# A change to a kernel

A Trainium2 kernel in Tile. Each change is traced through the code before it is run; then its result is given, and at the end why.

## The inputs

From the reference program:

~~~python
D_MODEL = 1024
BATCH = 1
SEQ = 1024
DEPTH = 1
HEAD_DIM = 64
POOL_WIDTH = D_MODEL // 4
POOL_WINDOWS = (2, 4, 8, 16)
POOL_GROUPS = len(POOL_WINDOWS)
POOL_GROUP_DIM = POOL_WIDTH // POOL_GROUPS
ATTN_WIDTH = D_MODEL - POOL_WIDTH
ATTN_HEADS = ATTN_WIDTH // HEAD_DIM
DILATION_CFG = ((128, 1), (512, 4), (2048, 16))
N_DIL = len(DILATION_CFG)
HEADS_PER_DIL = ATTN_HEADS // N_DIL
ATTN_OUT_WIDTH = HEADS_PER_DIL * HEAD_DIM
IN_PROJ_WIDTH = POOL_WIDTH + 3 * ATTN_WIDTH
OUT_PROJ_WIDTH = POOL_WIDTH + ATTN_OUT_WIDTH
ROT_DIM = HEAD_DIM // 4
ROPE_THETA = 500000.0
D_FF = 11 * D_MODEL // 4
CONV_WIDTH = 3
BLOCK = 128
NORM_EPS = 1e-6
N_MOD = 6
kernel_name = "hybrid_pool_dilated_attn_convffn_block"
_drawn_inputs = setup_inputs
def setup_inputs(seed: int = 0) -> dict:
    key = jax.random.key(seed)
    ks = jax.random.split(key, 20)
    f32 = jnp.float32
    nrm = lambda k, shape, s: jax.random.normal(k, shape, f32) * s
    L = DEPTH
    return {
        "x": nrm(ks[0], (BATCH, SEQ, D_MODEL), 1.0),
        "c": nrm(ks[1], (BATCH, D_MODEL), 1.0),
        "positions": jnp.broadcast_to(jnp.arange(SEQ, dtype=jnp.int32), (BATCH, SEQ)),
        "w_ada": nrm(ks[2], (L, D_MODEL, N_MOD * D_MODEL), D_MODEL ** -0.5),
        "b_ada": nrm(ks[3], (L, N_MOD * D_MODEL), 0.02),
        "g_pre_mix": 1.0 + nrm(ks[4], (L, D_MODEL), 0.05),
        "g_post_mix": 1.0 + nrm(ks[5], (L, D_MODEL), 0.05),
        "g_pre_ffn": 1.0 + nrm(ks[6], (L, D_MODEL), 0.05),
        "g_post_ffn": 1.0 + nrm(ks[7], (L, D_MODEL), 0.05),
        "w_in": nrm(ks[8], (L, D_MODEL, IN_PROJ_WIDTH), D_MODEL ** -0.5),
        "w_pool": nrm(ks[9], (L, POOL_GROUPS, POOL_GROUP_DIM, POOL_GROUP_DIM), POOL_GROUP_DIM ** -0.5),
        "b_pool": nrm(ks[10], (L, POOL_GROUPS, POOL_GROUP_DIM), 0.02),
        "pool_scale": 1.0 + nrm(ks[11], (L, POOL_WIDTH), 0.05),
        "w_out": nrm(ks[12], (L, OUT_PROJ_WIDTH, D_MODEL), OUT_PROJ_WIDTH ** -0.5),
        "w_up": nrm(ks[13], (L, D_MODEL, 2 * D_FF), D_MODEL ** -0.5),
        "conv_w": nrm(ks[14], (L, CONV_WIDTH, D_FF), CONV_WIDTH ** -0.5),
        "conv_b": nrm(ks[15], (L, D_FF), 0.02),
        "w_down": nrm(ks[16], (L, D_FF, D_MODEL), D_FF ** -0.5),
    }
def setup_inputs(seed=0):
    import zlib
    import numpy as np
    out = dict(_drawn_inputs(seed))
    spreads = {}
    factors = {'b_pool': 5.37, 'conv_b': 7.711}
    for name, (base, spread) in spreads.items():
        noise = np.random.default_rng([zlib.crc32(name.encode()), seed]).standard_normal(out[name].shape)
        drawn = base * np.exp(spread * noise) if base else spread * noise
        out[name] = __import__('jax').numpy.asarray(drawn.astype(out[name].dtype))
    for name, factor in factors.items():
        out[name] = (out[name] * factor).astype(out[name].dtype)
    return out
~~~

## The kernel

This version passes the check below. Parts that the changes do not touch are left out, as marked.

~~~python
from contextlib import ExitStack
import numpy as np
import concourse.bass as bass
import concourse.tile as tile
from concourse import mybir
from concourse._compat import with_exitstack
F32 = mybir.dt.float32
F32R = mybir.dt.float32r
I32 = mybir.dt.int32
AF = mybir.ActivationFunctionType
ALU = mybir.AluOpType
P = 128
S = 1024
D = 1024
NT = S // P
NK = D // P
DFF = 2816
NC_FF = DFF // P
# ... lines 19 to 25 left out
def _two_pi_parts():
    rest, parts = 2.0 * np.pi, []
    for _ in range(4):
        e = np.floor(np.log2(rest)) - 7
        c = np.floor(rest / 2.0**e) * 2.0**e
        parts.append(float(c))
        rest -= c
    parts.append(float(np.float32(rest)))
    return parts
COLS = {}
def _layout():
    at = 0
    for name, n in (
        ("g_pre_mix", 8), ("g_post_mix", 8), ("g_pre_ffn", 8), ("g_post_ffn", 8), ("b_ada", 48), ("c", 8),
        ("b_pool", 2), ("pool_scale", 2), ("conv_b", NC_FF), ("conv_w0", NC_FF), ("conv_w1", NC_FF),
        ("conv_w2", NC_FF), ("freq", 8),
    ):
        COLS[name] = (at, at + n)
        at += n
    return at
NCOL = _layout()
CONST = {}
def _const_layout():
    at = 0
    for name, n in (("ident", P), ("invw", 2), ("invn", 32), ("band", 2 * P), ("pairs", P)):
        CONST[name] = (at, at + n)
        at += n
    return at
NCONST = _const_layout()
LAST_X = (8, 6)
TURN_AT = ((5, 4, 0, 0), (6, 2, 0, 1), (6, 7, 1, 0), (7, 2, 1, 1), (8, 3, 2, 0), (8, 7, 2, 1), (9, 7, 3, 0), (10, 3, 3, 1))
START = "a0 x0 i0 x1 x2 x3 x4 x5 w0 a1 w1 a2 a3 w2 a4 a5 w3 a6 a7 x6 x7 m0"
WARM = (5, 5, 5)
NB = 2
NRM = 6
RT = 3
SPL = 3
MU = 2
LAG_0 = 8
ON_ACT = ((4, 0), (6, 1))
MSPL = 6
MLAG = (20, 48)
# ... lines 68 to 77 stand in the diff
SLOTS = ((2, 3), (4, 5), (0, 1), (6, 7))
LAG_QK, LAG_T, LAG_PV, LAG_AT, LAG_S, LAG_K, GAP = 9, 7, 4, 11, 16, 4, 4
@with_exitstack
def block_kernel(ctx: ExitStack, tc: tile.TileContext, x, pos, cols, rows, consts, w_ada_a, w_ada_b, w_in_u,
                 w_in_p, w_pool, w_out, w_up, w_down, out):
    nc = tc.nc
    cp = ctx.enter_context(tc.tile_pool(name="cp", bufs=1))
    sp = ctx.enter_context(tc.tile_pool(name="sp", bufs=2))
    rp = ctx.enter_context(tc.tile_pool(name="rp", bufs=2))
    r1 = ctx.enter_context(tc.tile_pool(name="r1", bufs=1))
    mr = [None]
    r2 = ctx.enter_context(tc.tile_pool(name="r2", bufs=1))
    wp = ctx.enter_context(tc.tile_pool(name="wp", bufs=6))
    pp = ctx.enter_context(tc.tile_pool(name="pp", bufs=1, space=bass.MemoryType.PSUM))
    PS = pp.tile([P, 8, 512], F32, name="PS")
    def bank(b, n=None):
        return PS[:, b, :] if n is None else PS[:, b, :n]
    def copy(eng, o, i):
        if eng is nc.scalar:
            nc.scalar.activation(o, i, AF.Copy)
        else:
            eng.tensor_copy(o, i)
    cst = cp.tile([P, NCONST], F32, name="cst")
    col = cp.tile([P, NCOL], F32, name="col")
    posi = cp.tile([P, NT], I32, name="posi")
    nc.sync.dma_start(col, cols)
# ... lines 104 to 122 left out
    def newton(sd, mean, n=1):
# ... lines 124 to 130 left out
        nc.vector.tensor_scalar(v, v, -0.5, 1.5, op0=ALU.mult, op1=ALU.add)
        return r0, v
    def rsqrt_parts(ssq, sd, n=1):
        return newton(sd, lambda v: nc.vector.tensor_scalar(v, ssq, 1.0 / D, EPS, op0=ALU.mult, op1=ALU.add), n)
# ... lines 135 to 137 left out
    def split(raw, wh, wl, hi_eng=None, lo_eng=None):
        copy(hi_eng or nc.scalar, wh, raw)
        (lo_eng or nc.vector).tensor_tensor(wl, raw, wh.bitcast(F32), ALU.subtract)
    def load_raw(src, n):
        raw = rp.tile([P, n], F32, name="raw", tag="raw")
        nc.sync.dma_start(raw, src)
        return raw
    def load_piece(src, n, lo_eng=None):
        raw = load_raw(src, n)
        wh = wp.tile([P, n], F32R, name="wh", tag="wh")
        wl = wp.tile([P, n], F32R, name="wl", tag="wl")
        split(raw, wh, wl, lo_eng=lo_eng)
        return wh, wl
    xv = x.rearrange("(t p) d -> p t d", p=P)
    def wide(name):
        parts = [r2.tile([P, 2, D], F32, name=f"{name}0", tag="r2a"), r2.tile([P, 2, D], F32, name=f"{name}1", tag="r2b"),
                 r2.tile([P, 4, D], F32, name=f"{name}2", tag="r2c")]
        return [parts[0][:, 0], parts[0][:, 1], parts[1][:, 0], parts[1][:, 1]] + [parts[2][:, i] for i in range(4)]
# ... lines 156 to 169 left out
    hh = r1.tile([P, NK, S], F32R, name="hh", tag="ra")
    hl_ = [r1.tile([P, n, S], F32R, name="hl", tag=t) for n, t in ((4, "rb0"), (2, "rb1"), (2, "rb2"))]
    hl = [hl_[0][:, k] for k in range(4)] + [hl_[i][:, k] for i in (1, 2) for k in range(2)]
    def unit_piece(u, j, lo_eng=None):
        return load_piece(w_in_u[u, :, 2 * j:2 * j + 2, :], 768, lo_eng)
    def load_unit(u):
        return [unit_piece(u, j) for j in range(4)]
    def proj_mm(o, t, ws, k):
        wh, wl = ws[k // 2]
        c0 = (k % 2) * 384
        a, b = hh[:, k, t * P:(t + 1) * P], hl[k][:, t * P:(t + 1) * P]
        nc.tensor.matmul(o, a, wh[:, c0:c0 + 384], start=k == 0, stop=False)
        nc.tensor.matmul(o, a, wl[:, c0:c0 + 384], start=False, stop=False)
        nc.tensor.matmul(o, b, wh[:, c0:c0 + 384], start=False, stop=k == 7)
# ... lines 184 to 190 left out
    def angles():
# ... lines 192 to 194 left out
        nc.vector.tensor_scalar(turns, ang, INV_2PI, MAGIC, op0=ALU.mult, op1=ALU.add)
        nc.vector.tensor_scalar(turns, turns, MAGIC, None, op0=ALU.subtract)
        for part in _two_pi_parts():
            nc.vector.scalar_tensor_tensor(ang, turns, -part, ang, op0=ALU.mult, op1=ALU.add)
# ... lines 199 to 202 left out
        nc.vector.tensor_scalar(cos, cos, -2.0, 1.0, op0=ALU.mult, op1=ALU.add)
# ... lines 204 to 214 left out
    def evac(un, t, b):
        m, j = divmod(t, 2)
        if m not in un.qs:
            un.qs[m] = bq.tile([P, 2, 256], F32, name="qs", tag="qs", bufs=2)
        nc.scalar.activation(un.qs[m][:, j], PS[:, b, 0:256], AF.Copy)
        if un.g == 0:
            nc.vector.tensor_copy(un.V[:, t], PS[:, b, 256:384])
            return
        vs = bq.tile([P, P], F32, name="vs", tag="vs", bufs=3)
        nc.vector.tensor_copy(vs, PS[:, b, 256:384])
        if un.g == 1:
            dst = vscr[1].rearrange("(r n i) c -> n i r c", r=4, n=2)[t // 4, 32 * (t % 4):32 * (t % 4) + 32]
        else:
            dst = vscr[2].rearrange("(r i) c -> i r c", r=16)[8 * t:8 * t + 8]
        nc.sync.dma_start(dst, vs)
    def rope(un, m):
        q4 = un.qs[m].rearrange("p t (a d) -> p t a d", d=HD)
        t1, t2 = q4[:, :, :, 0:8], q4[:, :, :, 8:16]
# ... lines 233 to 235 left out
        nc.vector.tensor_mul(tm[:, 0], t1, cb)
        nc.vector.tensor_mul(tm[:, 1], t2, sb)
        nc.vector.tensor_mul(tm[:, 2], t2, cb)
        nc.vector.tensor_mul(tm[:, 3], t1, sb)
        nc.vector.tensor_sub(t1, tm[:, 0], tm[:, 1])
        nc.vector.tensor_add(t2, tm[:, 2], tm[:, 3])
    un = Unit(0, None)
    with tc.tile_pool(name="st", bufs=2) as st:
        wa, raws = [], []
        def load(what, i):
# ... lines 246 to 251 left out
            elif what == "w":
                raws.append(load_raw(w_in_u[0, :, 2 * i:2 * i + 2, :], 768))
            else:
                w = st.tile([P, 8, 256], F32, name="wa", tag="wa", bufs=3)
                nc.sync.dma_start(w, w_ada_a[i])
                wa.append(w)
# ... lines 258 to 272 left out
        def mods(kc, part):
# ... lines 274 to 280 left out
            for j in ((1,), (2, 3))[part]:
                for i in range(2):
                    kb = 4 * i + j
                    nc.vector.scalar_tensor_tensor(accs[kc][:, i], w[:, kb], cact[:, kb:kb + 1], accs[kc][:, i],
                                                   op0=ALU.mult, op1=ALU.add)
# ... lines 286 to 291 left out
        def columns(kc):
            nc.vector.tensor_scalar(acol[:, kc:kc + 1], PS[:, 7, 257:258], bsc1[:, kc:kc + 1], cl("g_pre_mix", kc),
                                    op0=ALU.add, op1=ALU.mult)
# ... lines 295 to 299 left out
        def warm(n):
            for _ in range(n):
                nc.tensor.matmul(bank(5, P), ones, ones, start=True, stop=True)
# ... lines 303 to 308 left out
        def h_rest(g):
# ... lines 310 to 314 left out
            copy(nc.scalar, hh[:, 4 * g:4 * g + 4, NS * P:], h32)
            return h32
        def l_rest(g, h32):
            for i, o, n in ((0, hl_[0], 4),) if g == 0 else ((0, hl_[1], 2), (2, hl_[2], 2)):
                k = 4 * g + i
                nc.vector.tensor_tensor(o[:, :, NS * P:], h32[:, i:i + n], hh[:, k:k + n, NS * P:].bitcast(F32),
                                        ALU.subtract)
        def piece(j):
            wh = wp.tile([P, 768], F32R, name="wh", tag="wh")
            wl = wp.tile([P, 768], F32R, name="wl", tag="wl")
            split(raws[j], wh, wl)
            ws.append((wh, wl))
        def proj(kc, part, ts_=range(NS)):
            wh, wl = ws[kc // 2]
            cc = slice((kc % 2) * 384, (kc % 2) * 384 + 384)
            for t in ts_:
                if part:
                    nc.tensor.matmul(bank(t, 384), hl[kc][:, t * P:(t + 1) * P], wh[:, cc], start=False, stop=kc == 7)
                else:
                    a = hh[:, kc, t * P:(t + 1) * P]
                    nc.tensor.matmul(bank(t, 384), a, wh[:, cc], start=kc == 0, stop=False)
                    nc.tensor.matmul(bank(t, 384), a, wl[:, cc], start=False, stop=False)
        def h_chunk(kc):
# ... lines 338 to 340 left out
            copy(nc.scalar, hh[:, kc, 0:NS * P], h32)
            return h32
        def low(kc, h32):
            nc.vector.tensor_tensor(hl[kc][:, 0:NS * P], h32, hh[:, kc, 0:NS * P].bitcast(F32), ALU.subtract)
        with tc.manual_schedule(engines={ET.PE, ET.Activation, ET.DVE, ET.Pool}):
            order = START.split()
# ... lines 347 to 352 left out
            loads(order.index("a3"))
# ... lines 354 to 369 left out
            low(0, h32)
            for kc in range(1, NK):
# ... lines 372 to 388 left out
                low(kc, h32)
# ... lines 390 to 397 left out
            for t in range(NS):
# ... lines 399 to 402 left out
                if t < 2:
                    evac(un, t, t)
# ... lines 405 to 410 left out
    def mod_acc(s, hf):
        acc = cp.tile([P, 512], F32, name="macc", tag="macc")
        for kb in range(8):
# ... lines 414 to 417 left out
            else:
                nc.vector.scalar_tensor_tensor(acc, raw, cact2[:, kb:kb + 1], acc, op0=ALU.mult, op1=ALU.add)
        return acc
    def mod_row(s, brow, grow, o, mb, hf, later):
        acc = mod_acc(s, hf)
        sl = slice(hf * 512, (hf + 1) * 512)
        parts = []
        def parted():
            for name in ("mah", "mal"):
                parts.append(mr[0].tile([P, 512], F32R, name=name, tag="mraw", bufs=2))
            split(acc, *parts)
        def fin():
            for i in range(2):
                nc.tensor.matmul(bank(mb), onesr, parts.pop(0), start=i == 0, stop=i == 1)
            for r, op in ((brow, ALU.add), (grow, ALU.mult)):
                rw = mr[0].tile([P, 512], F32, name="mraw", tag="mraw", bufs=2)
                nc.sync.dma_start(rw, rows[r:r + 1, sl].to_broadcast([P, 512]))
                nc.vector.tensor_tensor(o[:, sl], bank(mb) if op == ALU.add else o[:, sl], rw, op)
        later(parted, True)
        later(fin)
    def mod_col(s, mb, hf, use, later):
        acc = mod_acc(s, hf)
        m = bank(mb)
        def fin():
# ... lines 442 to 444 left out
        later(fin)
# ... lines 446 to 451 left out
    class Queue:
        def __init__(self):
            self.slot, self.tasks, self.n, self.flush = 0, [], 0, False
        def at(self, due, fn, ok=None):
            self.n += 1
            self.tasks.append((due, self.n, fn, ok))
        def after(self, lag, fn, ok=None):
            self.at(self.slot + lag, fn, ok)
        def run(self, everything=False):
            self.flush = everything
            while True:
                due = [x for x in sorted(self.tasks, key=lambda x: x[:2])
                       if (everything or x[0] <= self.slot) and (x[3] is None or x[3]())]
                if not due:
                    return
                self.tasks.remove(due[0])
                due[0][2]()
# ... lines 469 to 471 left out
    Q = Queue()
# ... lines 473 to 476 left out
    def y_part(t, hf, i):
        pb, c = y_bank(t), ORDER[i]
        wh, wl = wo[c]
        sl = slice(hf * 512, (hf + 1) * 512)
        a, b = cat[c][0][:, t * P:(t + 1) * P], cat[c][1][:, t * P:(t + 1) * P]
        nc.tensor.matmul(bank(pb + hf), a, wh[:, sl], start=i == 0, stop=False)
        nc.tensor.matmul(bank(pb + hf), a, wl[:, sl], start=False, stop=False)
        nc.tensor.matmul(bank(pb + hf), b, wh[:, sl], start=False, stop=i == 3)
    with tc.tile_pool(name="bp", bufs=1) as bp, tc.manual_schedule(engines={ET.PE}):
# ... lines 486 to 493 left out
        def turn_qk(un, m):
# ... lines 495 to 503 left out
            for a, dst in ((0, un.qT), (1, un.kT)):
# ... lines 505 to 514 left out
                copy(nc.scalar if a else nc.vector, o, i)
# ... lines 516 to 518 left out
            un.ready = Q.slot + LAG_K
        def project(un, prev):
            def mm(t, lo=0, hi=NK):
                for k in range(lo, hi):
                    proj_mm(bank(t % 2, 384), t, un.ws, k)
# ... lines 524 to 526 left out
            if un.ui == 0:
                turned(0)
                for m in (1, 2):
                    mm(m + 5, 0, 4)
                    for t in range(2 * m, 2 * m + 2):
                        evac(un, t, t)
                    rope(un, m)
                    turned(m)
            for m in range(0 if un.ui else 3, 4):
                for t in range(2 * m, 2 * m + 2):
                    mm(t, 0 if un.ui else 4)
                    evac(un, t, t % 2)
                rope(un, m)
                turned(m)
        def attend(un, start, gap=GAP, blocks=range(NT)):
            for i, b in enumerate(blocks):
                need = 4 if un.g else b // 2 + 1
                Q.at(start + gap * i, lambda b=b: score(un, b),
                     lambda b=b, need=need: un.scored >= b and (Q.slot >= un.free or Q.flush) and (
                         un.turned > need or un.turned == need and (Q.slot >= un.ready or Q.flush)))
        def score(un, b):
# ... lines 548 to 558 left out
            for h in range(2):
                nc.vector.tensor_tensor_reduce(out=pm[:, h, 0:nk * P], in0=PS[:, 2 + h, 0:nk * P], in1=mask,
                                               op0=ALU.add, op1=ALU.max, scale=1.0, scalar=-3e38,
# ... lines 562 to 570 left out
        def turn_p(un, b, pm, U, nk, k0):
# ... lines 572 to 577 left out
            copy(nc.scalar if b % 2 else nc.vector, pt[:, 0:2 * nk * P], bank(tbk, 2 * nk * P))
            Q.after(LAG_PV, lambda: weigh(un, b, pt, U, nk, k0))
        def weigh(un, b, pt, U, nk, k0):
# ... lines 581 to 586 left out
            copy(nc.vector if b % 2 else nc.scalar, U[:, :, 0:HD], bank(6, P).rearrange("p (h d) -> p h d", h=2))
# ... lines 588 to 595 left out
        def merge(pr, b, U):
            us = [U]
            for g in (1, 2):
                R = bp.tile([P, 2, UW], F32, name="R", tag=f"R{g}", bufs=2)
                nc.sync.dma_start(R.rearrange("p h c -> p (h c)"), uscr[g][b * P:(b + 1) * P])
                us.append(R)
# ... lines 602 to 615 left out
            at = bp.tile([P, 2, HD], F32, name="at", tag="at", bufs=2)
            for h in range(2):
                nc.vector.tensor_scalar_mul(at[:, h], us[1][:, h, 0:HD], sm[:, 1, h:h + 1])
                for g in (2, 0):
                    nc.vector.scalar_tensor_tensor(at[:, h], us[g][:, h, 0:HD], sm[:, g, h:h + 1], at[:, h],
                                                   op0=ALU.mult, op1=ALU.add)
            Q.after(LAG_AT, lambda: turn_a(pr, b, at))
        def turn_a(pr, b, at):
            tbk = tbank()
            nc.tensor.transpose(bank(tbk, P), at.rearrange("p h d -> p (h d)"), ident)
            ch, cw = cat[2 + pr]
            sl = slice(b * P, (b + 1) * P)
            nc.scalar.activation(ch[:, sl], bank(tbk, P), AF.Copy)
            nc.vector.tensor_tensor(cw[:, sl], bank(tbk, P), ch[:, sl].bitcast(F32), ALU.subtract)
# ... lines 630 to 637 left out
        def pool(c, w, u, lag):
            wh, wl = w
            nc.vector.memset(u[:, 0:PAD], 0.0)
            for hf in range(2):
                o = bank(hf)
                for k in range(NK):
                    a, b = hh[:, k, hf * 512:(hf + 1) * 512], hl[k][:, hf * 512:(hf + 1) * 512]
                    ks = slice(k * P, (k + 1) * P)
                    nc.tensor.matmul(o, wh[:, ks], a, start=k == 0, stop=False)
                    nc.tensor.matmul(o, wh[:, ks], b, start=False, stop=False)
                    nc.tensor.matmul(o, wl[:, ks], a, start=False, stop=k == 7)
# ... lines 649 to 654 left out
            src, dst = u, sa
            steps = 2 if c == 0 else 4
            for s in range(steps):
                prt = slice(64 if s == steps - 1 else 0, P)
                sh = 1 << s
                if s == steps - 1:
                    nc.scalar.activation(dst[0:64, PAD:], src[0:64, PAD:], AF.Copy)
                nc.vector.tensor_add(dst[prt, PAD:], src[prt, PAD:], src[prt, PAD - sh:PAD + S - sh])
                src, dst = dst, (sb if dst is sa else sa)
            iw = cs("invw")[:, c:c + 1]
            invn = cst[:, CONST["invn"][0] + 16 * c:CONST["invn"][0] + 16 * c + 16]
            nc.vector.scalar_tensor_tensor(dst[:, PAD + 16:], src[:, PAD + 16:], iw, u[:, PAD + 16:], op0=ALU.mult,
                                           op1=ALU.subtract)
            nc.vector.tensor_mul(dst[:, PAD:PAD + 16], src[:, PAD:PAD + 16], invn)
# ... lines 669 to 673 left out
        def pool_mix(c, u, mix, hf):
            sl = slice(PAD + hf * 512, PAD + (hf + 1) * 512)
            nc.tensor.matmul(bank(7), wpd[:, c], mix[:, sl], start=True, stop=True)
            nc.scalar.activation(u[:, sl], bank(7), AF.Identity, bias=bps[:, c:c + 1], scale=cl("pool_scale", c))
            split(u[:, sl], *[x[:, hf * 512:(hf + 1) * 512] for x in cat[c]])
        prev = None
        for ui in range(5):
# ... lines 681 to 691 left out
            if MU <= ui <= MU + 2:
                for hf in range(2):
                    due = Q.slot + MLAG[hf]
                    later = lambda f, ahead=False, due=due: Q.at(due - MSPL * ahead, f)
# ... lines 696 to 708 left out
        wps.append(load_piece(w_in_p[0], 1024))
# ... lines 710 to 723 left out
    a1 = r1.tile([P, 2, 2, 4, S // 2], F32R, name="a1", tag="ra")
    raw_a = r1.tile([P, 2, 4, S // 2], F32, name="raw_a", tag="rb0")
    a22, a11 = raw_a[:, 0], raw_a[:, 1]
    a21, a12 = (r1.tile(half, F32, name="raw_b", tag=f"rb{i}") for i in (1, 2))
# ... lines 728 to 733 left out
    if True:
        ep = mid.enter_context(tc.tile_pool(name="ep", bufs=1))
        st8 = [{} for _ in range(NT)]
        def y_mm(t, lo, hi):
            for n in range(lo, hi):
# ... lines 739 to 771 left out
                    nc.tensor.transpose(PS[:, 6 + c // 512, c % 512:c % 512 + P], st8[2 * m + j]["xr"][:, k * P:(k + 1) * P],
                                        ident)
        def h_split(m, r):
            cols = slice((m % 2) * 256, (m % 2) * 256 + 256)
            dst = (a11, a12, a21, a22)[2 * (m // 2) + r][:, :, cols]
            for i in range(4):
                k = 4 * r + i
                nc.scalar.activation(dst[:, i], PS[:, 6 + i // 2, (i % 2) * 256:(i % 2) * 256 + 256], AF.Identity,
                                     bias=bcol2[:, k:k + 1], scale=acol2[:, k:k + 1])
            if m < 2:
                _, h, l = A["11" if r == 0 else "12"][0]
                split(dst, h[:, :, cols], l[:, :, cols])
        lo_t, hi_t, all_t = slice(0, 256), slice(256, 512), slice(0, 512)
        SRC = {"22": a22, "s2": a11, "s3": a21, "s4": a12}
        def parts(name, cols, of=(0, 1), lo_eng=None):
            for k, h, l in A[name][of[0]:of[-1] + 1]:
                split(SRC[name][:, k:k + h.shape[1], cols], h[:, :, cols], l[:, :, cols], lo_eng=lo_eng)
        def side(name, k):
            for k0, h, l in reversed(A[name]):
                if k >= k0:
                    return h[:, k - k0], l[:, k - k0]
        def pairs_of(name):
            tiles = [[wp.tile([P, 2, 512], F32R, name=name + x, tag="w" + x) for x in "hl"] for _ in range(2)]
            A[name] = [(2 * i, *t) for i, t in enumerate(tiles)]
# ... lines 796 to 805 stand in the diff
        TURNS = {(t, n): (m, r) for t, n, m, r in TURN_AT}
        up_load(0)
        up_load(1)
        with tc.manual_schedule(engines={ET.PE, ET.Activation, ET.DVE, ET.Pool}):
            def slot(key):
                if key in TURNS:
                    x_turn(*TURNS[key])
                    h_split(*TURNS[key])
            def step(t):
                y_stats(t)
                if t:
                    x_stats(t - 1)
                y_norm(t)
                if t:
                    x_norm(t - 1)
            root(cat[0][0][:, S - 1:S].bitcast(F32), scale=0.0)
            for t in range(3):
                y_mm(t, 6, 8)
                step(t)
            for t in range(3, NT):
                for n in range(8):
                    slot((t, n))
                    y_mm(t, n, n + 1)
                step(t)
            for c in range(AHEAD + 1):
                if c + 2 <= AHEAD:
                    up_load(c + 2)
                if c == 2:
                    raws = [rp.tile([P, 2, 512], F32, name="raws", tag="raw") for _ in range(2)]
                    raws = [t[:, i] for t in raws for i in range(2)]
                    for i in range(4):
# ... lines 837 to 844 stand in the diff
                    if (8 + c, n) == TURN_AT[-2][:2]:
                        sums(lo_t, range(4))
                        parts("s1", lo_t)
                        parts("s2", lo_t)
                    if (8 + c, n) == LAST_X:
                        x_stats(NT - 1)
                        x_norm(NT - 1)
                        s1 = r2.tile([P, 2] + half[1:], F32R, name="s1", tag="r2c")
                        A["s1"] = [(0, s1[:, 0], s1[:, 1])]
                        SRC["s1"] = r2.tile(half, F32, name="s1t", tag="r2a")
                        pairs_of("s2")
                    wh, wl = (x[:, n * P:(n + 1) * P] for x in wu[c])
                    ah, al = side("11" if n < 4 else "12", n % 4)
                    o = bank(SLOTS[c][n // 4])
                    nc.tensor.matmul(o, wh, ah, start=n % 4 == 0, stop=False)
                    nc.tensor.matmul(o, wh, al, start=False, stop=False)
                    nc.tensor.matmul(o, wl, ah, start=False, stop=n % 4 == 3)
            mid.close()
            fp = ctx.enter_context(tc.tile_pool(name="fp", bufs=1))
            p1 = fp.tile([P, 2, 512], F32R, name="p1")
            raw4 = [fp.tile(half, F32, name=f"rw{i}") for i in range(2)]
            VV = [fp.tile([P, S], F32, name=f"VV{i}") for i in range(3)]
            GG = fp.tile([P, 2, S], F32, name="GG")
            cv = fp.tile([P, S], F32, name="cv")
            q2 = fp.tile([P, 8, 8], F32, name="q2")
            UU = cp.tile([P, 2, 512], F32, name="UU", tag="gtg")
            def load4(c):
                if c < NC_FF:
                    nc.sync.dma_start(raw4[c % 2], w_up[c])
            load4(1)
            load4(2)
            ring = [(t[:, i], t[:, i + 1]) for t, i in ((p0, 0), (p0, 2), (p1, 0))]
            at = {"p": 0, "r": 0}
            W, TR = {}, {("t4", 0): b21}
            def start_piece(n, src):
                W[n, 0] = new_piece()
                split(src, *W[n, 0])
# ... lines 882 to 890 stand in the diff
                at[key] = 0
# ... lines 892 to 903 stand in the diff
                    nc.tensor.matmul(o, wh[:, ks], ah, start=k == 0, stop=False)
                    nc.tensor.matmul(o, wh[:, ks], al, start=False, stop=False)
# ... lines 906 to 947 stand in the diff
            start_piece("t3", b12)
# ... lines 949 to 960 stand in the diff
    gscr = tc.dram_tile([NC_FF // 2, 7, P, 512], F32, name="gscr")
    gtf_d = tc.dram_tile([1, D], F32, name="gtf_d")
    with tc.manual_schedule(engines={ET.PE, ET.Activation, ET.DVE, ET.Pool}):
# ... lines 964 to 974 stand in the diff
        def prep(n, c):
            b11, b21, b12, b22 = (raw4[c % 2][:, i] for i in range(4))
            if n == 5:
                if c > 1:
                    total("t4", c - 1, t2r, raw4[(c - 1) % 2][:, 1])
                    load4(c + 1)
                total("t1", c, b11, b12)
                key, src = "t1", TR["t1", c]
            elif n == 6:
# ... lines 984 to 991 stand in the diff
                total("t3", c, b12, b22)
                key, src = "t3", TR["t3", c]
            else:
# ... lines 995 to 1002 stand in the diff
            nc.vector.scalar_tensor_tensor(cv[:, 2:], g[:, :S - 2], cl("conv_w0", c), cv[:, 2:], op0=ALU.mult,
                                       op1=ALU.add)
            nc.scalar.activation(cv, cv, AF.Gelu_apprx_tanh)
        def gated(c, v):
            nc.vector.scalar_tensor_tensor(v, cv, -1.0, v, op0=ALU.mult, op1=ALU.mult)
            keep(c, c % 2, v[:, lo])
            if c % 2:
                keep(c, 2, v[:, hi])
        def keep(c, i, g):
            nc.sync.dma_start(gscr[c // 2, i], g)
        def act_sum(c, i):
            g0, g1 = VV[(c - 1) % 3], VV[c % 3]
            o, a, b, op = ((s1g, g1[:, hi], g0[:, hi], ALU.subtract), (g0[:, hi], g0[:, lo], g0[:, hi], ALU.subtract),
# ... lines 1016 to 1023 stand in the diff
                one = [done]
            ahead = [(n, k) for n in (2, 1) for k in one]
            old = [(4, c - 1)] * (c > 0)
            if c in SKIP or not ahead:
# ... lines 1028 to 1034 stand in the diff
            nc.sync.dma_start(raw, w_ada_b[3, hf, kb])
            if kb == 0:
                nc.vector.tensor_scalar_mul(acc, raw, cact2[:, 0:1])
            else:
                nc.vector.scalar_tensor_tensor(acc, raw, cact2[:, kb:kb + 1], acc, op0=ALU.mult, op1=ALU.add)
# ... lines 1040 to 1064 stand in the diff
        DW, R1, R2 = {}, [], []
        def load_down(dst, k, i, j):
            nc.sync.dma_start(dst, w_down[2 * k + i, :, j * 512:(j + 1) * 512])
        def prep_down(i):
            if i >= len(dq):
                return
            n, k = dq[i]
            act = fetch(gscr[k, {1: 0, 2: 1, 3: 6, 4: 2, 5: 3, 6: 4, 7: 5}[n]])
            w = new_piece()
            if n == 5:
                raw = R1[k]
            elif n == 6:
                raw = R2[k]
                load_down(raw, k, 1, 1)
                nc.gpsimd.tensor_tensor(raw, raw, R1[k], ALU.add)
            else:
                r = raw = new_raw()
                load_down(r, k, *{1: (0, 0), 2: (1, 0), 3: (1, 1), 4: (1, 0), 7: (1, 1)}[n])
                if n in (1, 7):
                    load_down(R1[k], k, 0, 1)
                    nc.gpsimd.tensor_tensor(R1[k], R1[k], r, ALU.add)
                    raw = r if n == 1 else R1[k]
                elif n == 4:
# ... lines 1088 to 1107 stand in the diff
                    R = r1.tile([P, 16, 512], F32, name="R1", tag="ra")
                    R1 += [R[:, j] for j in range(KD)]
# ... lines 1110 to 1131 stand in the diff
        extend(ring, "p", [(t[:, 2 * i], t[:, 2 * i + 1]) for t in more for i in range(2)])
        gtf = VV[1]
        nc.sync.dma_start(gtf, gtf_d.to_broadcast([P, D]))
        O = {}
        for n in ("u", "11", "12", "22"):
            ts_ = [wp.tile([P, 2, 512], F32, name="o" + n, tag=t) for t in ("wh", "wl")]
            O[n] = [ts_[i // 2][:, i % 2] for i in range(4)]
# ... lines 1139 to 1145 stand in the diff
            for k in ks:
                (gh, gl), (wh, wl) = DW[n, k]
                nc.tensor.matmul(o, gh[:, ts_], wh, start=k == 0, stop=False)
                nc.tensor.matmul(o, gh[:, ts_], wl, start=False, stop=False)
                nc.tensor.matmul(o, gl[:, ts_], wh, start=False, stop=k == KD - 1)
        def y_half(T, hf, y):
            sl = slice(hf * 512, (hf + 1) * 512)
            nc.scalar.activation(cv[:, sl], y, AF.Square, accum_out=q2[:, T, hf:hf + 1])
            nc.vector.tensor_mul(y, y, gtf[:, sl])
        def y_end(T, ys, order):
            q = q2[:, T]
            xr = raw4[1][:, 2 * (T % 2):2 * (T % 2) + 2].rearrange("p a b -> p (a b)")
            nc.sync.dma_start(xr, x1v[:, T])
            a, b = order
            nc.vector.tensor_scalar(q[:, 2:3], q[:, b:b + 1], 1.0 / D, EPS, op0=ALU.mult, op1=ALU.add)
            sd = sp.tile([P, 1], F32, name="sd", tag="sm_sd")
            nc.scalar.activation(sd, q[:, a:a + 1], AF.Sqrt, bias=q[:, 2:3], scale=1.0 / D)
            r0, v = newton(sd, lambda v: nc.vector.tensor_scalar(v, q[:, a:a + 1], 1.0 / D, q[:, 2:3], op0=ALU.mult,
                                                                 op1=ALU.add))
            nc.vector.tensor_scalar_mul(q[:, 3:4], v, r0)
            for hf in order:
                sl = slice(hf * 512, (hf + 1) * 512)
                nc.vector.scalar_tensor_tensor(ys[hf], ys[hf], q[:, 3:4], xr[:, sl], op0=ALU.mult, op1=ALU.add)
                nc.sync.dma_start(out[T * P:(T + 1) * P, sl], ys[hf])
        def out_sum(n, t):
            o, u, y11, y12, y22 = dbank(n, t), O["u"][t], O["11"][t], O["12"][t], O["22"][t]
            if n == 1:
                copy(nc.scalar, u, o)
# ... lines 1174 to 1192 left out
        for i, (n, k) in enumerate(dq):
            while ready < i + AHEAD_D:
                prep_down(ready)
                ready += 1
            if n == DOWN[-1] and k > KD - ENDS:
                continue
            ks = range(k, KD) if n == DOWN[-1] and k == KD - ENDS else (k,)
# ... lines 1200 to 1203 left out
def _host(inputs):
# ... lines 1205 to 1208 left out
    cols = np.concatenate(
# ... lines 1210 to 1234 left out
    w_up = f["w_up"][0].reshape(2, 4, P, 2, NC_FF, P).transpose(4, 2, 3, 0, 1, 5).reshape(NC_FF, P, 4, 512)
    return {
        "x": f["x"][0], "pos": f["positions"][0].reshape(NT, P).T, "cols": cols, "rows": rows, "consts": consts,
        "w_ada_a": w_ada_a, "w_ada_b": w_ada_b, "w_in_u": w_in_u, "w_in_p": w_in_p,
        "w_pool": f["w_pool"][0].reshape(2, P, 64), "w_out": f["w_out"][0].reshape(4, P, 1024), "w_up": w_up,
        "w_down": f["w_down"][0].reshape(NC_FF, P, 1024),
    }
def kernel(**inputs):
# ... lines 1243 to 1246 left out
    for name, a in _host(inputs).items():
        a = np.ascontiguousarray(a)
        arrays[f"in_{name}_dram"] = a
        args.append(nc.dram_tensor(f"in_{name}_dram", a.shape, mybir.dt.from_np(a.dtype), kind="ExternalInput").ap())
    args.append(nc.dram_tensor("out_0_dram", (1, S, D), F32, kind="ExternalOutput").ap()[0])
# ... lines 1252 to 1255 left out
~~~

## The check

Each version is built for the chip and then run in the instruction-level simulator with its race detector on. The run must end, and the outputs must be finite and agree with the reference within bounds. A version can fail by a data race, a semaphore race, a deadlock, NaN or inf, wrong values, a read of memory that it has not written, or a refusal by the build. The simulator fills memory that was never written with NaN and refuses most reads of bytes that still belong to an earlier tile. Tile gives a tile its slot at its first write; tiles of one tag take their slots in the order in which the code first writes them, while other ready work may be reordered; a deadlock over slots is found when the kernel is built. The race detector takes semaphore waits and drains, with what follows from them, as order. Queue order serves between TensorE's matmuls and transposes, except in the row-tile case below; on another engine it does not order a compute instruction's write after an earlier compute instruction's read, whatever the distance. It also counts as data races, when nothing orders them, two engines on one PSUM bank and 32-partition quadrant, reads included; two matmuls from different row tiles of one tiling mode into one bank and quadrant; and two Pool instructions in which different Q7 cores both read or both write the same 16 partitions, the cores being counted from each operand's start partition. A wait on an engine's compute instruction covers its earlier compute instructions. Most reads of SBUF or PSUM bytes last written under another tensor's name are refused, padding included.

## Change 1, to the kernel above

~~~diff
--- before.py
+++ after.py
@@ -68,10 +68,9 @@
 SPACE = 3
 AHEAD = 3
 GATE_AT = 16
-SKIP = (0, 7, 14)
-LAST_4 = 0
+SKIP = (0, 1, 4)
 ENDS = 6
-S_LAG = 3
+LAG_LO, LAG_EV = 1, 1
 AHEAD_D = 6
 LEAD = 6
 RAWS = 4
@@ -796,10 +795,9 @@
         def sums(cols, which):
             m11, m12, m21, m22, m1 = (x[:, :, cols] for x in (a11, a12, a21, a22, SRC["s1"]))
             for i in which:
-                eng, o, a, b, op = ((nc.vector, m1, m22, m21, ALU.subtract), (nc.vector, m11, m1, m11, ALU.add),
-                                    (nc.vector, m12, m11, m12, ALU.subtract),
-                                    (nc.vector if cols == lo_t else nc.gpsimd, m21, m11, m22, ALU.subtract))[i]
-                eng.tensor_tensor(o, a, b, op)
+                o, a, b, op = ((m1, m22, m21, ALU.subtract), (m11, m1, m11, ALU.add), (m12, m11, m12, ALU.subtract),
+                               (m21, m11, m22, ALU.subtract))[i]
+                nc.vector.tensor_tensor(o, a, b, op)
         wu = {}
         def up_load(c):
             wu[c] = load_piece(w_up[c, :, 0:2], 1024)
@@ -837,8 +835,6 @@
                         nc.sync.dma_start(raws[i], w_up[0, :, i])
                     b11, b21, b12, b22 = raws
                     t2r = cp.tile([P, 512], F32, name="t2r", tag="macc")
-                    for o, a, b in ((b11, b11, b12), (t2r, b11, b22), (b12, b12, b22), (b21, b21, t2r)):
-                        nc.gpsimd.tensor_tensor(o, a, b, ALU.add)
                     p0 = r2.tile([P, 4, 512], F32R, name="p0", tag="r2b")
                 for n in range(8):
                     slot((8 + c, n))
@@ -882,9 +878,8 @@
             def first(c):
                 if c >= NC_FF:
                     return
-                a, b = (bank(x) for x in SLOTS[c % 4])
-                copy(nc.scalar, UU[:, c % 2], a)
-                nc.vector.tensor_add(GG[:, c % 2, 0:512], UU[:, c % 2], b)
+                copy(nc.scalar, UU[:, c % 2], done_with(1, c))
+                nc.vector.tensor_add(GG[:, c % 2, 0:512], UU[:, c % 2], done_with(2, c))
             def extend(of, key, new):
                 k = at[key] % len(of)
                 of[:] = new + of[k:] + of[:k]
@@ -892,12 +887,18 @@
             def new_piece():
                 at["p"] += 1
                 return ring[(at["p"] - 1) % len(ring)]
-            USES = {1: ("11", 1, 0), 2: ("12", 2, 1), 3: ("s4", 3, 1), 4: ("22", "t4", 0), 5: ("s1", "t1", 1),
-                    6: ("s2", "t2", 0), 7: ("s3", "t3", 0)}
+            USES = {1: ("11", 1), 2: ("12", 2), 3: ("s4", 3), 4: ("22", "t4"), 5: ("s1", "t1"), 6: ("s2", "t2"),
+                    7: ("s3", "t3")}
+            used = {(n, c): SLOTS[c][n - 1] for c in range(AHEAD + 1) for n in (1, 2)}
+            idle = []
+            def done_with(n, c):
+                idle.append(used[n, c])
+                return bank(used.pop((n, c)))
             def product(n, c):
-                a, w, b = USES[n]
+                a, w = USES[n]
                 wh, wl = W.pop((w, c))
-                o = bank(LAST_4 if (n, c) == (4, NC_FF - 1) else SLOTS[c % 4][b])
+                used[n, c] = idle.pop(0)
+                o = bank(used[n, c])
                 for k in range(4):
                     ks = slice(k * P, (k + 1) * P)
                     ah, al = side(a, k)
@@ -906,42 +907,41 @@
                     nc.tensor.matmul(o, wl[:, ks], ah, start=False, stop=k == 3)
             lo, hi = slice(0, 512), slice(512, 1024)
             def evac(n, c):
-                a, b = (bank(x) for x in SLOTS[c % 4])
                 u, v = UU[:, c % 2], VV[c % 3]
                 if n == 6:
-                    nc.vector.tensor_sub(u, u, a)
-                    nc.vector.tensor_add(v[:, hi], u, b)
+                    nc.vector.tensor_sub(u, u, done_with(6, c))
+                    nc.vector.tensor_add(v[:, hi], u, done_with(5, c))
                 elif n == 3:
-                    nc.vector.tensor_add(v[:, lo], v[:, hi], b)
+                    nc.vector.tensor_add(v[:, lo], v[:, hi], done_with(3, c))
                 elif n == 7:
-                    nc.vector.tensor_add(u, u, a)
-                    nc.vector.tensor_add(v[:, hi], v[:, hi], a)
+                    o = done_with(7, c)
+                    nc.vector.tensor_add(u, u, o)
+                    nc.vector.tensor_add(v[:, hi], v[:, hi], o)
                 elif n == 4:
-                    if c == NC_FF - 1:
-                        a = bank(LAST_4)
                     g = GG[:, c % 2]
-                    nc.vector.tensor_add(g[:, hi], u, a)
+                    nc.vector.tensor_add(g[:, hi], u, done_with(4, c))
                     nc.scalar.activation(cv, g, AF.Identity, bias=cl("conv_b", c), scale=cl("conv_w2", c))
-                    LATER.append((0, lambda: taps(c, g)))
-                    LATER.append((1, lambda: gated(c, v)))
-            v, u = VV[0], UU[:, 0]
-            a, b = (bank(x) for x in SLOTS[0])
+            def start_sum(n, o, a, b):
+                TR[n, 0] = o
+                nc.vector.tensor_tensor(o, a, b, ALU.add)
             sums(hi_t, (0, 1))
+            start_sum("t1", b11, b11, b12)
             start_piece("t1", b11)
             parts("s1", hi_t)
             first(0)
-            sums(hi_t, (2, 3))
+            product(5, 0)
+            sums(hi_t, (2,))
             parts("s2", hi_t)
+            start_sum("t2", t2r, b11, b22)
             start_piece("t2", t2r)
-            product(5, 0)
+            product(6, 0)
+            first(1)
             start_piece(3, b22)
-            product(6, 0)
-            nc.vector.tensor_add(v[:, hi], u, b)
             pairs_of("s4")
             parts("s4", all_t)
-            nc.vector.tensor_sub(u, u, a)
-            nc.vector.tensor_sub(v[:, hi], v[:, hi], a)
             product(3, 0)
+            sums(hi_t, (3,))
+            start_sum("t3", b12, b12, b22)
             more = r1.tile(half, F32R, name="more", tag="rb2")
             ring[:] = [(more[:, 2 * i], more[:, 2 * i + 1]) for i in range(2)]
             at["p"] = 0
@@ -949,12 +949,10 @@
             pairs_of("s3")
             parts("s3", all_t)
             product(7, 0)
+            evac(6, 0)
+            start_sum("t4", b21, b21, t2r)
             evac(3, 0)
-            first(1)
             A["22"] = [(0, *(r2.tile(half, F32R, name="b22", tag=t) for t in ("r2a", "r2b")))]
-            parts("22", all_t, lo_eng=nc.gpsimd)
-            more = r1.tile([P, 8, 512], F32R, name="more", tag="rb0")
-            ring += [(more[:, 2 * i], more[:, 2 * i + 1]) for i in range(4)] + [(p1[:, 0], p1[:, 1])]
             s1g = cp.tile([P, 512], F32, name="s1g", tag="cst")
             gm = r1.tile(half, F32, name="gm", tag="rb1")
             pool_r = [b11, b12, b22, gm[:, 2], gm[:, 3], b21]
@@ -964,11 +962,15 @@
         def new_raw():
             at["r"] += 1
             return pool_r[(at["r"] - 1) % len(pool_r)]
-        def fetch(src):
+        def fetch(src, low=True):
             r, w = new_raw(), new_piece()
             nc.sync.dma_start(r, src)
-            split(r, *w)
-            return w
+            copy(nc.scalar, w[0], r)
+            if low:
+                lower(r, *w)
+            return w if low else (w, r)
+        def lower(r, wh, wl):
+            nc.vector.tensor_tensor(wl, r, wh.bitcast(F32), ALU.subtract)
         def total(n, c, a, b):
             t = TR[n, c] = t2r if n == "t2" else new_raw()
             nc.gpsimd.tensor_tensor(t, a, b, ALU.add)
@@ -984,8 +986,9 @@
                 total("t2", c, TR["t1", c], b22)
                 key, src = "t2", t2r
             elif n in (1, 2):
-                W[n, c] = fetch(w_up[c, :, n - 1])
-                return
+                w, r = fetch(w_up[c, :, n - 1], False)
+                W[n, c] = w
+                return lambda: lower(r, *w)
             elif n == 3:
                 key, src = 3, b22
             elif n == 7:
@@ -995,8 +998,9 @@
                 if c == NC_FF - 1:
                     total("t4", c, t2r, b21)
                 key, src = "t4", TR["t4", c]
-            W[key, c] = new_piece()
-            split(src, *W[key, c])
+            w = W[key, c] = new_piece()
+            copy(nc.scalar, w[0], src)
+            return lambda: lower(src, *w)
         def taps(c, g):
             nc.vector.scalar_tensor_tensor(cv[:, 1:], g[:, :S - 1], cl("conv_w1", c), cv[:, 1:], op0=ALU.mult,
                                        op1=ALU.add)
@@ -1016,8 +1020,9 @@
                            (g0[:, lo], s1g, g0[:, lo], ALU.add), (g1[:, lo], g0[:, lo], g1[:, lo], ALU.subtract))[i]
             nc.vector.tensor_tensor(o, a, b, op)
             keep(c, (3, 5, 4, 6)[i], o)
-        steps, done, FIRST = [], AHEAD, {}
+        steps, done, START_AT = [], AHEAD, {}
         for c in range(NC_FF):
+            START_AT[c] = len(steps)
             one = []
             if c not in SKIP and done < NC_FF - 1:
                 done += 1
@@ -1028,7 +1033,6 @@
                 steps += [(5, c), (6, c)] + old + [(3, c), (7, c)]
             else:
                 steps += [(5, c)] + old + [(6, c)] + ahead + [(3, c), (7, c)]
-            FIRST[len(steps) - 3 + (len(ahead) == 0)] = c + 1
         steps.append((4, NC_FF - 1))
         def gate_acc(hf, kb):
             raw, acc = gm[:, 0], gm[:, 1]
@@ -1040,25 +1044,42 @@
             if kb == 7:
                 nc.sync.dma_start(raw[0:1], rows[5:6, hf * 512:(hf + 1) * 512])
         def gate_sum(hf, c):
-            o = bank(SLOTS[(c + 2) % 4][1])
+            used["gate", c] = idle.pop(0)
+            o = bank(used["gate", c])
             nc.tensor.matmul(o, ones, gm[:, 1], start=True, stop=True)
             row, g, sl = gm[0:1, 0], gm[0:1, 1], slice(hf * 512, (hf + 1) * 512)
             nc.sync.dma_start(g, rows[7:8, sl])
-            nc.vector.tensor_tensor(row, o[0:1], row, ALU.add)
+            def add():
+                nc.vector.tensor_tensor(row, done_with("gate", c)[0:1], row, ALU.add)
             def fin():
                 nc.vector.scalar_tensor_tensor(row, row, -1.0 if hf else 1.0, g, op0=ALU.mult, op1=ALU.mult)
                 nc.sync.dma_start(gtf_d[:, sl], row)
-            LATER.append((2, fin))
-        EXTRA, LATER = {}, []
+            at_step(now[0] + 1, add)
+            at_step(now[0] + 3, fin)
+        tasks, now, EXTRA = [], [4], {}
+        def at_step(i, f):
+            tasks.append((i, len(tasks), f))
+            tasks.sort(key=lambda t: t[:2])
+        def run_tasks(upto, n=10**6):
+            while n and tasks and tasks[0][0] <= upto:
+                tasks.pop(0)[2]()
+                n -= 1
+        def finish_4(c):
+            i, g, v = now[0], GG[:, c % 2], VV[c % 3]
+            at_step(i + 1, lambda: taps(c, g))
+            at_step(i + 2, lambda: gated(c, v))
+            for k in range(4 * (c % 2)):
+                at_step(i + 3 + k, lambda k=k: act_sum(c, k))
+        def later_evac(n, c):
+            if n in (3, 4, 6, 7):
+                at_step(now[0] + LAG_EV, lambda: (evac(n, c), finish_4(c) if n == 4 else None))
         for hf, c in ((0, GATE_AT), (1, GATE_AT + 3)):
             i = steps.index((5, c))
             EXTRA.setdefault(i, []).append(lambda hf=hf, c=c: gate_sum(hf, c))
             for kb in range(8):
                 EXTRA.setdefault(i - 14 + kb, []).append(lambda hf=hf, kb=kb: gate_acc(hf, kb))
-        for j in range(NC_FF // 2):
-            i4 = steps.index((4, 2 * j + 1))
-            for i in range(4):
-                EXTRA.setdefault(i4 + S_LAG + i, []).append(lambda j=j, i=i: act_sum(2 * j + 1, i))
+        for c in range(1, NC_FF - 1):
+            EXTRA.setdefault(START_AT[c] + 5, []).append(lambda c=c: at_step(now[0], lambda: first(c + 1)))
         DOWN = (1, 2, 6, 5, 3, 7, 4)
         KD = NC_FF // 2
         dq = [(n, k) for n in DOWN for k in range(KD)]
@@ -1088,20 +1109,27 @@
                     nc.gpsimd.tensor_tensor(r, r, R2[k], ALU.add)
             split(raw, *w)
             DW[n, k] = act, w
-        ready = [4]
-        def prep_up(to):
+        ready, lows = [4], []
+        def prep_up(to, low):
             while ready[0] < min(to, len(steps)):
-                prep(*steps[ready[0]])
+                lows.append(prep(*steps[ready[0]]))
                 ready[0] += 1
-        prep_up(5)
+            while lows and ready[0] - len(lows) < min(low, len(steps)):
+                lows.pop(0)()
+        prep_up(5, 5)
+        parts("22", all_t)
+        more = r1.tile([P, 8, 512], F32R, name="more", tag="rb0")
+        ring += [(more[:, 2 * i], more[:, 2 * i + 1]) for i in range(4)] + [(p1[:, 0], p1[:, 1])]
+        prep_up(6, 6)
         evac(7, 0)
-        prep_up(6)
         for i, (n, c) in enumerate(steps):
             if i < 4:
                 continue
+            now[0] = i
             for f in EXTRA.get(i, ()):
                 f()
-            prep_up(i + 1 + min(LEAD, i - 2))
+            to = i + 1 + min(LEAD, i - 2)
+            prep_up(to, to - LAG_LO)
             left = len(steps) - i
             if left <= 5:
                 if not R1:
@@ -1110,22 +1138,17 @@
                     extend(pool_r, "r", [raw4[0][:, j] for j in range(4)] + [R[:, j] for j in range(KD, 16)])
                 for j in {5: (0, 1), 4: (2,), 3: (3,), 1: (4,)}.get(left, ()):
                     prep_down(j)
-            due = [f for d, f in LATER if d == 0]
-            LATER[:] = [(d - 1, f) for d, f in LATER if d]
-            for f in due:
-                f()
+            run_tasks(i)
+            while not idle:
+                run_tasks(10**6, 1)
             product(n, c)
-            evac(n, c)
-            first(FIRST.get(i, NC_FF))
+            later_evac(n, c)
             if (n, c) == (5, NC_FF - 1):
                 more = r2.tile([P, 8, 512], F32R, name="tail", tag="r2c")
                 extend(ring, "p", [(more[:, 2 * j], more[:, 2 * j + 1]) for j in range(4)])
-        for d, f in LATER:
-            f()
-        for i in sorted(EXTRA):
-            if i >= len(steps):
-                for f in EXTRA[i]:
-                    f()
+        while tasks:
+            now[0] = tasks[0][0]
+            run_tasks(now[0])
     with tc.manual_schedule(engines={ET.PE}):
         ready = 5
         more = [r2.tile([P, 4, 512], F32R, name="tail", tag=t) for t in ("r2a", "r2b")]
@@ -1139,7 +1162,7 @@
         more = [wp.tile([P, 2, 512], F32, name="R2", tag=t) for t in ("wh", "wl") for _ in range(2)]
         R2 += [t[:, i] for t in more for i in range(2)] + [GG[:, i // 2, (i % 2) * 512:(i % 2) * 512 + 512] for i in range(3)]
         def dbank(n, t):
-            return bank(((6, 7, 2, 3), (0, 1, 4, 5))[DOWN.index(n) % 2][t])
+            return bank(idle[4 * (DOWN.index(n) % 2) + t])
         def down(n, t, ks):
             o = dbank(n, t)
             ts_ = slice(t * P, (t + 1) * P)
~~~

### Trace

1. Diff, in order.
 - Constants: `SKIP` becomes (0,1,4). `LAST_4` and `S_LAG` go; `LAG_LO, LAG_EV = 1, 1` arrive.
 - `sums` runs wholly on VectorE.
 - The four Pool adds for t1, t2, t3, t4 go and return as `start_sum` on VectorE.
 - PSUM banks become dynamic: `used`, `idle`, `done_with`; `first`, `product`, `evac`, `gate_sum` and `dbank` use them.
 - The chunk 0 prologue is reordered. `parts("22")` and the rb0 `more` ring move behind `prep_up(5, 5)`.
 - `prep` now returns a deferred `lower`.
 - `LATER`/`FIRST` become `tasks`, `at_step`, `START_AT`.

2. Step list. `done` starts at 3. Chunks 0, 1 and 4 add nothing ahead. c=2 gives 4, c=3 gives 5, c=5 gives 6, up to c=20 giving 21. That is 18 chunks, 4..21, so every P1/P2 exists. `START_AT`: 0, 4, 9, 16, 23, 28, then 28+7(c-5); c=20 at 133, c=21 at 140, and `(4, 21)` is step 145 of 146.

3. Banks in the prologue. `used` starts with all eight and `idle` is empty. `first(0)` frees 2, 3. `product(5, 0)` takes 2 and `product(6, 0)` takes 3. `first(1)` frees 4, 5. `product(3, 0)` takes 4 and `product(7, 0)` takes 5. `evac(6, 0)` frees 3, 2, `evac(3, 0)` frees 4, `evac(7, 0)` frees 5. No `pop(0)` meets an empty list.

4. Can `while not idle` spin for ever with no tasks? Step 4 starts with [3,2,4,5].
 - Steps 4 and 5 leave two; step 6 evacuates (6,1) and frees two; steps 7 and 8 free one each before their product.
 - Step 9 runs `evac(7, 1)` and `first(2)`: six free, then five after the product.
 - Steps 12 and 13 take two for chunk 4, leaving four; step 14 runs `first(3)`.
 - In steady chunks the count stays between four and six. At step 28, after skipped chunk 4, all eight are free. `gate_sum` pops one of about five. The spin is never entered.

5. Is a bank overwritten before it is read? `done_with` appends the bank in the same Python call that issues its reader, so a later `product` is always coded after the reader. `evac(7)` pops once and holds `o` for both reads. `PS` is one tile, so that code order becomes a dependency. The Trainium skill's PSUM page asks for guarding by bank and quadrant; whole banks are handed over here.

6. Chunk 0 arithmetic. Before: u=P1-P6, v hi=P1+P5-P6, v lo=v hi+P3. Now `evac(6, 0)` gives u=P1-P6 and v hi=u+P5, and `evac(3, 0)` precedes `evac(7, 0)`. Equal. `start_sum` uses the old four formulas in the old order: t1=b11+b12, t2r=t1+b22, b12=b12+b22, b21=b21+t2r. `TR["t4", 0]` is still b21.

7. Operands against products. `parts("s1", hi_t)` precedes `product(5, 0)`. `sums(hi_t, (2,))` precedes `parts("s4", all_t)`. `sums(hi_t, (3,))` reads a11 and a22, both unchanged, before `parts("s3", all_t)`. Each W key is written before its pop.

8. Slots. a12 (rb2) is last read by `parts("s4")`, before `more` on rb2; the later `sums` only slices it. a22/a11 (rb0) are last read by `parts("22", all_t)`, which now stands before rb0's `more`. a21 (rb1) is read by `parts("s3")` before gm. r2b held p0, read by products 5 and 6; r2a held s1t, read by `parts("s1", hi_t)`; both precede the b22 writes. p1 was read by `product(3, 0)`.

9. Ring. t3 takes ring[0] and step 4 takes ring[1] while there are two entries. Then seven: step 5 takes ring[2], step 9 ring[6], step 10 ring[0]. In steady state prep i+6 reuses the piece of product i-1, already issued.

10. Deferred `lower`: can its source be overwritten first? At i=5 preps 7 and 8 run, then lows 6 and 7. At i=6 prep 9, (5,2), reloads `raw4[1]`; the low of (3,1), reading b22 of that buffer, was index 7 and already ran. The one left is (7,1), whose source is a `new_raw`. At i=7 t2r is rewritten while low 10, (4,1), reads b22 from the pool. Later the pending low before each (5,c) is (7,c-1), again a pool raw, and the pool has six entries. Before product i, lows below i+6 are issued (i+2 at i=4); at i=140 all 146 are.

11. Task order. The key `(i, len(tasks))` is not monotone, so tasks of one step may swap. Which could share a step?
 - START+3: `evac(6, c)` and `taps(c-1)`; different u, v, cv, g.
 - START+5: `first(c+1)` and `act_sum(c-1, 0)`; UU/GG against VV/s1g.
 - Step 9: `gated(0)` on VV[0] and cv, `evac(7, 1)` on VV[1] and UU[1], `first(2)` on UU[0], GG[0].
 All are independent; a swap only permutes free banks.

12. UU/GG lifetimes. `first(2)` at 9 follows `evac(4, 0)` at 7 and `taps(0)` at 8. `first(5)` at 28 follows `evac(4, 3)` at 26 and taps at 27. `first(6)` at 33 follows product (1,6) at 32. `first(21)` at 138 follows its products at 136 and 137, and evac (6,21) is at 142.

13. VV lifetimes, tightest after the skipped chunk. `act_sum(3, k)` runs at 29..32 on VV[2] and VV[0]. `evac(6, 5)` at 31 writes VV[2] hi, last used by k=1 at 30. k=2 at 31 uses only lo, so a swap is harmless. `evac(3, 5)` writes lo at 34, after k=3 at 32. At the end `act_sum(19, 3)` is at 141 and `evac(6, 21)` at 142.

14. cv. `gated(3)` 28 precedes `evac(4, 4)` 30; `gated(20)` 145 precedes `evac(4, 21)` 146. The tail loop runs taps 147, gated 148, sums 149..152 with `now[0]` set each time.

15. Gate: `gate_sum` at START(16), add at +1, `fin` at +3; the second `gate_acc` begins at START(17), +7. gm[:, 0:2] is outside `pool_r`.

16. Tail. r2c's `tail` follows `product(5, 21)`, the last s1 reader. R1 on "ra" at step 141 follows product (1,21) at 137. raw4[0] joins the pool then, after chunk 20's reads. `dbank` indexes `idle`: every `used` key is popped, so it holds eight distinct banks. The left-out lines of the down phase are not judged.

17. Weighing. No fault was found in bank accounting, ring reuse or lifetimes. The riskiest new access is `evac(6, 5)` writing VV[2] hi while chunk 3's sums finish; it is closed by `at_step(i + 3 + k, ...)`, which puts the last hi use at step 30. The forecast is a pass, with residual risk in unseen lines.

Verdict before the run: it passes the check (chance of passing: 86 in 100).

### Result

The version passed the check. It also gave the right result on a Trainium2 chip.

## Why change 1 passed

A near version deadlocked:

~~~text
DeadlockException: Deadlock detected!
Tile R1_7375 (needed by I-7380, InstDMACopy from kernel.py::1090) is waiting for a slot of tag 'ra' of pool 'r1' (bufs=1); all of that tag's slots are held by a1_4141.
Tile more_4883 (needed by I-4894, InstActivation from kernel.py::96) is waiting for a slot of tag 'rb0' of pool 'r1' (bufs=1); all of that tag's slots are held by raw_a_4142.
If the tiles on a line above must be live at the same time, raise bufs= for their tag or give some of them another tag.
  line 1275, in kernel: with tile.TileContext(nc) as tc:
~~~

From that version to this one:

~~~diff
--- before.py
+++ after.py
@@ -954,6 +954,4 @@
             evac(3, 0)
             A["22"] = [(0, *(r2.tile(half, F32R, name="b22", tag=t) for t in ("r2a", "r2b")))]
-            more = r1.tile([P, 8, 512], F32R, name="more", tag="rb0")
-            ring += [(more[:, 2 * i], more[:, 2 * i + 1]) for i in range(4)] + [(p1[:, 0], p1[:, 1])]
             s1g = cp.tile([P, 512], F32, name="s1g", tag="cst")
             gm = r1.tile(half, F32, name="gm", tag="rb1")
@@ -1119,6 +1117,8 @@
             while lows and ready[0] - len(lows) < min(low, len(steps)):
                 lows.pop(0)()
-        prep_up(6, 5)
+        prep_up(5, 5)
         parts("22", all_t)
+        more = r1.tile([P, 8, 512], F32R, name="more", tag="rb0")
+        ring += [(more[:, 2 * i], more[:, 2 * i + 1]) for i in range(4)] + [(p1[:, 0], p1[:, 1])]
         prep_up(6, 6)
         evac(7, 0)
~~~

The weak place is tag `rb0` of pool `r1` (bufs=1). `raw_a`, with a22 inside, must be fully read by `parts("22", all_t)` before `more` can take the slot.

The piece count decides when `more` is first written. `t3` takes `ring[0]` of the two `rb2` pieces and step 4, (5,1), takes `ring[1]`. Step 5, (6,1), takes `ring[2]`, the first `rb0` piece. This version runs `prep_up(5, 5)`, then `parts("22", all_t)`, creates `more`, extends the ring, and only then runs `prep_up(6, 6)`.

The near version extended the ring first and called `prep_up(6, 5)` before `parts("22", all_t)`. The low part of step 5 was deferred, but its `copy(nc.scalar, w[0], src)` was not. That is the message's I-4894, an InstActivation needing `more_4883` while `raw_a_4142` holds `rb0`. ScalarE's order is fixed under `manual_schedule`, so the high copies of `parts("22")`, needed to release `raw_a`, stood behind it. The `R1_7375` line, waiting on `a1_4141`, is likely downstream: a1's readers include later products.

The rule comes from the stated checker rule and the message: a tile gets its slot at its first write, and a one-slot tag needs the old tile's readers issued first.

The trace in hindsight. The forecast was right. Steps 8 and 9 decided it together: `parts("22", all_t)` stands before `rb0`'s `more`, and step 5 is the first to take `ring[2]`.

Step 4 is false twice. "In steady chunks the count stays between four and six": from chunk 5 on it is six or seven after each product, and seven or eight before. "`gate_sum` pops one of about five": it meets seven idle banks. The conclusion that the spin is never entered stands. Step 10's bound on the lows leaves out the ramp: at i=5, 6 and 7 only the lows below i+3, i+4 and i+5 are issued before the product, and i+6 holds from i=8. Each product's own low still comes before it.

The pass settles for the build and the simulator the doubts about tile lifetimes, task swaps and the down-phase lines the trace left unjudged; the chip run also gave the right result.

To carry over. When a prepare call is split into a high copy now and a low part later, and its pieces come from a ring that includes a tile on a one-slot tag, count which call first takes that tile's piece and check that every read of the tag's previous tile is issued before that first write.
